# A change to a kernel

A Trainium2 kernel in raw Bass. Each change is traced through the code before it is run; then its result is given, and at the end why.

## The inputs

From the reference program:

~~~python
D_MODEL = 2048
BATCH = 1
SEQ = 256
DEPTH = 2
N_META = 16
CHUNK = 64
Q_BLOCK = 128
NORM_EPS = 1e-6
A_HEADS = 8
A_HEAD_DIM = 128
A_Q_RANK = 512
A_KV_RANK = 256
IDX_HEADS = 16
IDX_DIM = 64
TOPK_MAX = 256
TOPK_FRAC = 4
B_HEADS = 8
B_HEAD_DIM = 128
CONV_K = 4
C_HEADS = 8
C_QK_DIM = 256
C_V_DIM = 512
ROT_BASE = 10000.0
D_FF = -(-8 * D_MODEL // (3 * 256)) * 256
A_WIDTH = A_HEADS * A_HEAD_DIM
B_WIDTH = B_HEADS * B_HEAD_DIM
HY_IN_SIZES = (A_Q_RANK, A_KV_RANK, IDX_DIM, IDX_HEADS, 3 * B_WIDTH, B_WIDTH, B_HEADS, B_HEADS)
HY_IN_COLS = sum(HY_IN_SIZES)
C_QK_WIDTH = C_HEADS * C_QK_DIM
C_V_WIDTH = C_HEADS * C_V_DIM
RET_IN_SIZES = (C_QK_WIDTH, C_QK_WIDTH, C_V_WIDTH, C_V_WIDTH)
RET_IN_COLS = sum(RET_IN_SIZES)
N_EVEN = (DEPTH + 1) // 2
N_ODD = DEPTH // 2
kernel_name = 'hybrid_dsa_gdn_retention_trunk'
_drawn_inputs = setup_inputs
def setup_inputs(seed: int = 0) -> dict:
    key = jax.random.key(seed)
    keys = iter(jax.random.split(key, 32))
    f32 = jnp.float32
    def normal(shape, scale):
        return jax.random.normal(next(keys), shape, f32) * scale
    def gain(shape):
        return 1.0 + normal(shape, 0.02)
    ne, no = N_EVEN, N_ODD
    a_log = jnp.log(jax.random.uniform(next(keys), (ne, B_HEADS), f32, 1.0, 16.0))
    dt = jnp.exp(jax.random.uniform(next(keys), (ne, B_HEADS), f32,
                                    math.log(1e-3), math.log(1e-1)))
    return {
        'x': normal((BATCH, SEQ, D_MODEL), 1.0),
        'meta_tokens': normal((N_META, D_MODEL), 1.0),
        'mix_norm_pre': gain((DEPTH, D_MODEL)),
        'mix_norm_post': gain((DEPTH, D_MODEL)),
        'ffn_norm_pre': gain((DEPTH, D_MODEL)),
        'ffn_norm_post': gain((DEPTH, D_MODEL)),
        'hy_w_in': normal((ne, D_MODEL, HY_IN_COLS), D_MODEL ** -0.5),
        'dsa_q_norm': gain((ne, A_Q_RANK)),
        'dsa_w_uq': normal((ne, A_Q_RANK, A_WIDTH), A_Q_RANK ** -0.5),
        'dsa_w_qidx': normal((ne, A_Q_RANK, IDX_HEADS * IDX_DIM), A_Q_RANK ** -0.5),
        'dsa_kv_norm': gain((ne, A_KV_RANK)),
        'dsa_w_ukv': normal((ne, A_KV_RANK, 2 * A_WIDTH), A_KV_RANK ** -0.5),
        'dsa_kidx_norm': gain((ne, IDX_DIM)),
        'gdn_conv_w': normal((ne, CONV_K, 3 * B_WIDTH), CONV_K ** -0.5),
        'gdn_a_log': a_log,
        'gdn_dt_bias': dt + jnp.log(-jnp.expm1(-dt)),
        'gdn_o_norm': gain((ne, B_HEAD_DIM)),
        'hy_w_out': normal((ne, A_WIDTH + B_WIDTH, D_MODEL), (A_WIDTH + B_WIDTH) ** -0.5),
        'ret_w_in': normal((no, D_MODEL, RET_IN_COLS), D_MODEL ** -0.5),
        'ret_w_out': normal((no, C_V_WIDTH, D_MODEL), C_V_WIDTH ** -0.5),
        'ffn_w_gate': normal((DEPTH, D_MODEL, D_FF), D_MODEL ** -0.5),
        'ffn_w_up': normal((DEPTH, D_MODEL, D_FF), D_MODEL ** -0.5),
        'ffn_w_down': normal((DEPTH, D_FF, D_MODEL), D_FF ** -0.5),
    }
def setup_inputs(seed=0):
    import zlib
    import numpy as np
    out = dict(_drawn_inputs(seed))
    spreads = {}
    factors = {'ffn_norm_post': 2.968, 'dsa_kv_norm': 4.69, 'gdn_o_norm': 8.0}
    for name, (base, spread) in spreads.items():
        noise = np.random.default_rng([zlib.crc32(name.encode()), seed]).standard_normal(out[name].shape)
        drawn = base * np.exp(spread * noise) if base else spread * noise
        out[name] = jnp.asarray(drawn.astype(out[name].dtype))
    for name, factor in factors.items():
        out[name] = (out[name] * factor).astype(out[name].dtype)
    return out
~~~

## The kernel

This version passes the check below. Parts that the changes do not touch are left out, as marked.

~~~python
from contextlib import ExitStack
import numpy as np
import concourse.bass as bass
from concourse import mybir
F32 = mybir.dt.float32
F32R = mybir.dt.float32r
ACT = mybir.ActivationFunctionType
ALU = mybir.AluOpType
AX = mybir.AxisListType
P = 128
D = 2048
META = 16
SEQ = 256
T = META + SEQ
KC = D // P
DFF = 5632
HEADS = 8
EPS = 1e-6
BLK = [(0, 128), (128, 128), (256, 16)]
ROW = [(0, 128), (128, 256), (384, 272)]
# ... lines 21 to 23 left out
IDX_DIM = 64
CH = 91
NCH = 3
LP = CH * NCH
LEVELS = 7
WHOLE = 5
# ... lines 30 to 40 left out
    table, at = {}, [0, 0, 0]
# ... lines 42 to 50 left out
        at = [x + y for x, y in zip(at, sizes)]
# ... lines 52 to 97 left out
        self.sem, self.names = sem, names.split()
    def after(self, name, rnd=0):
        return rnd * len(self.names) + (self.names.index(name) + 1)
def trunk(nc, a, out):
    ctx = ExitStack()
    st = stage_table()
    with ctx:
        def sb(name, shape, dt=F32, c=ctx):
            return c.enter_context(nc.sbuf_tensor(name, shape, dt))
# ... lines 107 to 118 left out
        ones = sb("ones", [P, P])
        ident = sb("ident", [P, P])
        sq = sb("sq", [P, 2, T])
        r_pre = sb("r_pre", [P, T])
        r_post = sb("r_post", [P, T])
        r_col = sb("r_col", [P, 3])
        sq_sum = sb("sq_sum", [P, T])
        eps_col = sb("eps_col", [P, 2])
        scratch = sb("scratch", [P, 2])
# ... lines 128 to 133 stand in the diff
            cq_hi = sb("cq_hi", [P, 4, T], F32R, first)
# ... lines 135 to 141 stand in the diff
            widx0 = sb("widx0", [P, IDX_HEADS // 2], F32, first)
            fold = sb("fold", [P, 90], F32, first)
            fold_w = sb("fold_w", [P, 2, 16], F32, first)
            levels = sb("levels", [CH, LEVELS, CH], F32, first)
# ... lines 146 to 155 stand in the diff
            qkv = sb("qkv", [P, 3, LP], F32, first)
            gate = sb("gate", [P, T], F32, first)
            kq = sb("kq", [P, 4, LP], F32, first)
            dec = sb("dec", [P, LP], F32, first)
            state = sb("state", [P, P], F32, first)
            v_new = sb("v_new", [CH, NCH, P], F32, first)
            kd_last = sb("kd_last", [CH, NCH], F32, first)
# ... lines 163 to 169 left out
            gsel = dsa_s[0:HEADS, 0:2 * LP].rearrange("p (w t) -> p w t", w=2)
# ... lines 171 to 189 left out
        q_some = [gate[:, 0:2 * P], v_h[:, 1:3, :].rearrange("p c t -> p (c t)")]
        q_last = state[:, :]
        c1 = [0]
        lat = carve(c1, [P, 8, T])
        c2 = [0]
        at = carve(c2, [CH, NCH, CH])
        at_l = carve(c2, [CH, NCH, CH])
        qk = carve(c2, [CH, NCH, CH])
        tm = carve(c2, [CH, NCH, CH])
        tt = carve(c2, [CH, NCH, CH])
        ym = carve(c2, [CH, NCH, CH])
        kbg = carve(c2, [CH, NCH, P])
        kd = carve(c2, [CH, NCH, P])
        vb = carve(c2, [CH, NCH, P])
        wneg = carve(c2, [P, LP])
# ... lines 205 to 220 left out
        ps = ctx.enter_context(nc.psum_tensor("ps", [P, 8, 512], F32))
        BK_SUM, BK_D0, BK_D1, BK_0, BK_1, BK_2, BK_3 = 2, 2, 3, 4, 5, 6, 7
# ... lines 223 to 252 left out
        dots = sem("dots")
        relued = sem("relued")
        scored = sem("scored")
        packed = sem("packed")
        TV = Steps(sem("top_dve"), " ".join(f"m{i} r{i}" for i in range(TOPK // 8)) + " chosen")
        causal = sem("causal")
        bias_done = sem("bias_done")
        CV = Steps(sem("conv_dve"), "t00 t01 t02 t03 t10 t11 t12 t13 t20 t21 t22 t23")
        CA = Steps(sem("conv_act"), "silu0 silu1 silu2 gate")
        DP = Steps(sem("dsa_pe"), "logits vturned turned attended")
# ... lines 263 to 274 stand in the diff
        quarter_lo = sem("quarter_lo")
        GG = Steps(sem("gdn_pool"), " ".join(f"lev{i}" for i in range(1, WHOLE)))
        FP = Steps(sem("gate_pe"), "osum")
        FA = Steps(sem("gate_act"), "o ln rnorm y_hi")
        FV = Steps(sem("gate_dve"), "om0 om1 y_lo")
        RP = Steps(sem("ret_pe"), "vt0 vt1 vt2 vt3 scores o osum")
        RV = Steps(sem("ret_dve"), "s s2 recip gr y y_lo")
# ... lines 282 to 297 left out
        def halves(width):
            if width <= HALF_W:
                return [(slice(0, width), 2)]
            return [(slice(0, HALF_W), 1), (slice(HALF_W, width), 1)]
        @block.sync
        def _(sp):
            sp.dma_start(gains[:], a["gains"]).then_inc(gains_in, 16)
            sp.dma_start(raw[:, 0], a["w_latent"][0]).then_inc(piece_in[0], 16)
            for i in range(4):
                sp.dma_start(h[:, 4 * i:4 * i + 4, :], a["x_t"][:, 4 * i:4 * i + 4, :]).then_inc(h_in[i], 16)
                if i == 0:
                    sp.dma_start(ones[:], a["ones"]).then_inc(ones_in, 16)
                if i == 1:
                    sp.dma_start(raw[:, 1], a["w_latent"][1]).then_inc(piece_in[1], 16)
            sp.dma_start(ident[:], a["ident"]).then_inc(const_in, 16)
            sp.dma_start(lat_gain[:, :], a["lat_gain"]).then_inc(const_in, 16)
# ... lines 314 to 369 left out
            for k0, k1 in ((0, 4), (4, 8), (8, 12), (12, 14), (14, 16)):
                sp.wait_ge(h_ready, 3 * KC + k1)
                sp.dma_start(out[:, k0:k1, :], h[:, k0:k1, META:T]).then_inc(out_done, 16)
# ... lines 373 to 382 left out
        def _(pe):
            def mm(o, lhs, rhs, start, stop):
                return nc.tensor.matmul(o, lhs, rhs, start=start, stop=stop)
# ... lines 386 to 448 left out
            def fresh_pair(base, tile0, norm, t0):
                behind = 1 if norm else 10
                pe.wait_ge(lo_ready, 2 * base + 1)
                for k in range(KC + behind):
# ... lines 453 to 461 left out
                    if norm == 0 and k < KC:
                        half = fresh_lo(norm, k, t0)
                        if k in (7, KC - 1):
                            half.then_inc(products, 1)
# ... lines 466 to 471 left out
                    if norm and k < KC:
                        half = fresh_lo(norm, k, t0)
                        if k in (7, KC - 1):
                            half.then_inc(products, 1)
# ... lines 476 to 522 left out
            for _ in range(24):
                mm(ps[:, BK_2, 0:P], conv_acc[:, 2, 0:P], conv_acc[:, 2, 0:P], True, True)
# ... lines 525 to 528 left out
            def part(i, s, k0, k1, ahead=None, quarter=None):
# ... lines 530 to 533 left out
                elif k0 == 0:
                    open_tile(piece + s, tile + s)
                last = multiply(ps[:, s % 2, 0:T], s % 2, k0, k1 - k0, lambda k: x_hi[:, k0 + k],
                                lambda k: x_lo[:, k0 + k], k0 == 0, k1 == KC, piece=piece + s, ahead=ahead)
                if k1 == KC:
                    last.then_inc(products, 1)
            def index_pair(i, slot):
                for c in INDEX_AT.get((i, slot), ()) if isinstance(i, int) else ():
                    if c >= 2:
                        pe.wait_ge(relued, c - 1)
                    if i == 2:
# ... lines 545 to 558 stand in the diff
                        last.then_inc(dots, 1)
                    elif c == FOLD2:
                        pe.wait_ge(LV.sem, LV.after("widx"))
                        pe.wait_ge(relued, FOLD0)
                        for q in range(2):
                            last = mm(ps[0:16, bank, 0:T], fold_w[:, q, :], dsa_s[:, q * T:(q + 1) * T], q == 0, q == 1)
# ... lines 565 to 573 stand in the diff
                multiply(ps[:, 0, 0:T], 0, 0, 4, lambda k: cq_hi[:, k], lambda k: cq_lo[:, k]).then_inc(products, 1)
            def dsa_kv(i, bank=BK_D0):
                piece, _, tile, _ = dsa_at(i)
                open_tile(piece + 1, tile + 1)
                multiply(ps[:, 1, 0:T], 1, 0, 2, lambda k: ckv_hi[:, k, 0:T], lambda k: ckv_lo[:, k, 0:T]
                         ).then_inc(products, 1)
                multiply(ps[:, bank, 0:T], 1, 2, 2, lambda k: ckv_hi[:, k, 0:T], lambda k: ckv_lo[:, k, 0:T]
                         ).then_inc(products, 1)
            def dsa_vturn(i):
                pe.wait_ge(DA.sem, DA.after("probs", i))
                for b, (q0, n) in enumerate(BLK):
                    last = nc.tensor.transpose(ps[0:n, BK_D1, b * P:(b + 1) * P], p_t[:, q0:q0 + n], ident[:])
                last.then_inc(DP.sem, 1)
            def dsa_logits(i, g=None):
                if g is not None:
                    pe.wait_ge(GA.sem, GA.after("ln", g))
                pe.wait_ge(drained, dsa_at(i)[2] + 2)
                pe.wait_ge(DA.sem, DA.after("vt", i))
                for b, (q0, n) in enumerate(BLK):
                    keys = ROW[b][1]
                    o = ps[0:n, BK_D0, 128 * b:128 * b + keys] if b < 2 else ps[0:n, BK_D1, 0:keys]
                    last = mm(o, q_h[:, q0:q0 + n], k_h[:, 0:keys], True, True)
                last.then_inc(DP.sem, 1)
            def dsa_turn(i):
                dsa_vturn(i)
                for kb, (c0, qf, nq) in enumerate(TROW):
                    k0, nk = BLK[kb]
                    for b, (q0, n) in enumerate(BLK):
                        if b >= kb:
                            c = c0 + q0 - qf
                            last = nc.tensor.transpose(ps[0:nk, BK_D0, c:c + n],
                                                       dsa_s[0:n, ROW[b][0] + k0:ROW[b][0] + k0 + nk],
                                                       ident[0:n, 0:n])
# ... lines 607 to 615 left out
            def c(n):
                return slice(n * CH, (n + 1) * CH)
            def out_sum(i):
                pe.wait_ge(FA.sem, FA.after("o", i))
                mm(ps[:, BK_1, 0:T], ones[:], o_sq, True, True).then_inc(FP.sem, 1)
            def gdn_sums(i):
                pe.wait_ge(gdn_squared, i + 1)
                for w in range(2):
                    if isinstance(i, int) and i == 0:
                        last = mm(ps[:, BK_0 + w, 0:T], ones[:], kq[:, 2 + w, 0:T], True, True)
                    else:
                        last = mm(ps[:, BK_D0 + w, 0:T], ones[:], qk_sq[:, w], True, True)
                last.then_inc(gdn_summed, 1)
            def gdn_spread(i, f):
                pe.wait_ge(GV.sem, GV.after("select", i))
                mm(ps[:, BK_2, 0:LP + 1], ones_two[:], gsel_two[:, 0, :], True, True)
                mm(ps[:, BK_3, 0:LP + 1], ones_two[:], gsel_two[:, 1, :], True, True).then_inc(GP.sem, 1)
            def gdn_scores(i):
                pe.wait_ge(GV.sem, GV.after("kb", i))
                for n in range(NCH):
                    mm(ps[0:CH, BK_0, c(n)], kq[:, 0, c(n)], kq[:, 2, c(n)], True, True)
                for n in range(NCH):
                    last = mm(ps[0:CH, BK_1, c(n)], kq[:, 0, c(n)], kq[:, 1, c(n)], True, True)
                last.then_inc(GP.sem, 1)
            def gdn_turn(i):
                pe.wait_ge(GV.sem, GV.after("arg", i))
                pe.wait_ge(GA.sem, GA.after("decayed", i))
                pe.wait_ge(CA.sem, CA.after("silu2", i))
                for n in range(NCH):
                    nc.tensor.transpose(ps[0:CH, BK_2, n * P:(n + 1) * P], kq[:, 0, c(n)], ident[:])
                for n in range(NCH):
                    last = nc.tensor.transpose(ps[0:CH, BK_3, n * P:(n + 1) * P], qkv[:, 2, c(n)], ident[:])
                last.then_inc(GP.sem, 1)
            def gdn_tm0(i):
                pe.wait_ge(GV.sem, GV.after("tt0", i))
                for n in range(NCH):
                    last = nc.tensor.transpose(ps[0:CH, BK_0, c(n)], tt[:, n], ident[0:CH, 0:CH])
                last.then_inc(GP.sem, 1)
            def gdn_y_ready(i, l):
                if l < WHOLE:
                    pe.wait_ge(GG.sem, GG.after(f"lev{l}", i))
                if l == 1:
                    pe.wait_ge(GA.sem, GA.after("tm0", i))
                else:
# ... lines 660 to 667 stand in the diff
                    if l < WHOLE:
                        last = mm(ps[0:CH, BK_1, c(n)], at_l[:, n], tm[:, n], True, True)
                    else:
                        z, m = 1 << l, min(1 << l, CH - (1 << l))
                        last = mm(ps[0:m, BK_1, n * z:n * z + z], at[0:z, n, z:z + m], tm[0:z, n, 0:z], True, True)
                last.then_inc(GP.sem, 1)
            def gdn_z(i, l, ready=True):
                if ready:
                    gdn_z_ready(i, l)
                if l >= WHOLE:
                    z, m = 1 << l, min(1 << l, CH - (1 << l))
                    low = slice(z, z + m)
                    if l < LEVELS - 1:
                        for n in range(NCH):
                            last = mm(ps[0:m, BK_0, n * z:n * z + z], tt[low, n, low], ym[low, n, 0:z], True, True)
                        last.then_inc(GP.sem, 1)
                    for n in range(NCH):
# ... lines 685 to 696 stand in the diff
                for n in range(NCH):
                    last = mm(ps[:, BK_1, c(n)], kbg[:, n], tt[:, n], True, True)
                last.then_inc(GP.sem, 1)
            def gdn_v(i, n):
                if n:
                    pe.wait_ge(GV.sem, GV.after(f"s{n - 1}", i))
                mv = mm(ps[0:CH, BK_3, n * P:(n + 1) * P], tt[:, n], vb[:, n], True, n == 0)
                if n:
                    if n == 1:
                        pe.wait_ge(GA.sem, GA.after("w", i))
                    mv = mm(ps[0:CH, BK_3, n * P:(n + 1) * P], wneg[:, c(n)], state[:], False, True)
                mv.then_inc(GP.sem, 1)
            def gdn_o(i, n):
                pe.wait_ge(GA.sem, GA.after(f"vn{n}", i))
                if n:
                    mm(ps[:, BK_0, c(n)], state[:], kq[:, 3, c(n)], True, False)
                if n < NCH - 1:
                    mm(ps[:, BK_2, 0:P], kd[:, n], v_new[:, n], True, True).then_inc(GP.sem, 1)
                last = mm(ps[:, BK_0, c(n)], v_new[:, n], qk[:, n], n == 0, True)
                if n == NCH - 1:
                    last.then_inc(GP.sem, 1)
            def mixer_body(i, g, f, d):
                first = isinstance(i, int) and i == 1
                if d is not None:
# ... lines 721 to 723 left out
                    dsa_kv(d, BK_0)
                elif f is not None:
# ... lines 726 to 743 left out
                early = 12 if isinstance(i, int) else 8
                part(i, 0, 6, early)
# ... lines 746 to 822 left out
            mm(ps[:, BK_1, 0:T], ones[:], q_index[:, 6], True, True).then_inc(LP_.sem, 1)
# ... lines 824 to 975 left out
            def ret_round(i, norm=None):
# ... lines 977 to 991 left out
                for kb, (c0, q0, nq) in enumerate(RROW):
                    k0, nk = BLK[kb]
# ... lines 994 to 1013 left out
                mm(ps[:, BK_2, 0:SEQ], ones[:], ret_sq[:, 0], True, True).then_inc(RP.sem, 1)
# ... lines 1015 to 1025 left out
        def _(act):
            def split_hi(nth, width, piece, signals, step=1, parts=(0, 1)):
                if 0 in parts:
                    act.wait_ge(piece_in[piece % 2], 16 * nth)
                for b, (cut, count) in enumerate(halves(width)):
# ... lines 1031 to 1034 left out
                    nc.scalar.activation(w_hi[:, piece % 2, cut], raw[:, piece % 2, cut],
                                         ACT.Copy).then_inc(hi_ready, count)
# ... lines 1037 to 1132 left out
            def split_head(i, s, parts=(0, 1)):
                piece, sig, _, loads = head_at(i)
                w = 4 * P if s == 4 and not (isinstance(i, int) and i < LAG - 1) else FULL
                for p in parts:
# ... lines 1137 to 1145 left out
                    nc.scalar.activation(w_hi[:, s % 2, cut], raw[:, s % 2, cut], ACT.Copy).then_inc(hi_ready, count)
# ... lines 1147 to 1164 left out
            nc.scalar.activation(q_index[:, 0:7], lat[:, 0:7], ACT.Square).then_inc(LA.sem, 1)
# ... lines 1166 to 1172 left out
            nc.scalar.activation(cq_hi[:], lat[:, 0:4], ACT.Copy).then_inc(LA.sem, 1)
            act.wait_ge(LV.sem, LV.after("norm_kv"))
            nc.scalar.activation(ckv_hi[:, :, 0:T], lat[:, 4:6], ACT.Copy).then_inc(LA.sem, 1)
            split_head(0, 3)
            split_head(0, 4)
            def take_index(t):
                act.wait_ge(products, INDEX_Q[1] + t + 1)
                act.wait_ge(drained, INDEX_Q[2] + t)
                nc.scalar.activation(q_index[:, t], ps[:, t % 2, 0:T], ACT.Copy).then_inc(drained, 1)
# ... lines 1182 to 1198 left out
            def index_pair(i, slot):
                for c in INDEX_AT.get((i, slot), ()) if isinstance(i, int) else ():
                    bank, at0 = BK_D0 + c % 2, T * (c % 2)
                    act.wait_ge(dots, c + 1)
                    if c == FOLD0:
                        nc.scalar.activation(p_t[0:64, 0:P], ps[0:64, bank, 0:P], ACT.Copy).then_inc(relued, 1)
                    elif c == FOLD2:
                        nc.scalar.activation(p_t[64:80, 0:T], ps[0:16, bank, 0:T], ACT.Copy).then_inc(relued, 1)
                    else:
                        keys = P if c < LAST2 else T if c < FOLD0 else 2 * P
# ... lines 1209 to 1212 left out
            def silu(i, s, g):
                act.wait_ge(CV.sem, CV.after(f"t{s}3", i))
                if g is not None:
                    if s < 2:
                        act.wait_ge(GV.sem, GV.after("kq", g))
                    else:
                        act.wait_ge(GP.sem, GP.after("turned", g))
# ... lines 1220 to 1225 left out
            def dsa_vt(i, bank=BK_D0):
                act.wait_ge(products, dsa_at(i)[1] + 3)
                nc.scalar.activation(p_t[:, 0:T], ps[:, bank, 0:T], ACT.Copy).then_inc(DA.sem, 1)
            def dsa_values(i):
                act.wait_ge(DP.sem, DP.after("vturned", i))
                nc.scalar.activation(v_h[:, 0:2].rearrange("p b t -> p (b t)"), ps[:, BK_D1, 0:2 * P], ACT.Copy)
                nc.scalar.activation(v_h[0:16, 2], ps[0:16, BK_D1, 2 * P:3 * P], ACT.Copy).then_inc(DA.sem, 1)
            def dsa_exp(i):
                act.wait_ge(DV.sem, DV.after("maxed", i))
                for b, (q0, n) in enumerate(BLK):
                    c0, keys = ROW[b]
                    last = nc.scalar.activation(dsa_s[0:n, c0:c0 + keys], dsa_s[0:n, c0:c0 + keys], ACT.Exp,
                                                bias=mx[0:n, b:b + 1], accum_out=rs[0:n, b:b + 1])
                last.then_inc(DA.sem, 1)
            def dsa_probs(i):
                act.wait_ge(DV.sem, DV.after("recips", i))
                for b, (q0, n) in enumerate(BLK):
                    c0, keys = ROW[b]
                    last = nc.scalar.activation(dsa_s[0:n, c0:c0 + keys], dsa_s[0:n, c0:c0 + keys], ACT.Copy,
                                                scale=rinv[0:n, b:b + 1])
                last.then_inc(DA.sem, 1)
            def dsa_turned(i):
                act.wait_ge(DP.sem, DP.after("turned", i))
                nc.scalar.activation(p_t[:, 0:416], ps[:, BK_D0, 0:416], ACT.Copy)
                nc.scalar.activation(p_t[0:16, 416:432], ps[0:16, BK_D0, 416:432], ACT.Copy).then_inc(DA.sem, 1)
            def dsa_y(i):
                act.wait_ge(DP.sem, DP.after("attended", i))
                apart()
                nc.scalar.activation(y_hi[:, ds1(i), :], ps[:, BK_D1, 0:T], ACT.Copy).then_inc(DA.sem, 1)
            def gdn_square(i):
                act.wait_ge(CA.sem, CA.after("silu1", i))
                to = kq[:, 2:4, 0:T] if isinstance(i, int) and i == 0 else qk_sq
                nc.scalar.activation(to, qkv[:, 0:2, 0:T], ACT.Square).then_inc(gdn_squared, 1)
            def gdn_ln(i):
                act.wait_ge(gdn_summed, i + 1)
                bank = BK_0 if isinstance(i, int) and i == 0 else BK_D0
                nc.scalar.activation(kq[:, 2:4, 0:T], ps[:, bank:bank + 2, 0:T], ACT.Ln, bias=eps_col[:, 0:1]
                                     ).then_inc(GA.sem, 1)
            def gdn_rnorm(i):
                act.wait_ge(GA.sem, GA.after("ln", i))
                nc.scalar.activation(kq[:, 2:4, 0:T], kq[:, 2:4, 0:T], ACT.Exp, scale=-0.5).then_inc(GA.sem, 1)
            def gdn_decayed(i):
                act.wait_ge(GP.sem, GP.after("spread", i))
                nc.scalar.activation(dec[:], ps[:, BK_2, 0:LP], ACT.Exp).then_inc(GA.sem, 1)
            def gdn_decmat(i):
                act.wait_ge(GV.sem, GV.after("arg", i))
                nc.scalar.activation(kd_last[:], kd_last[:], ACT.Exp)
                nc.scalar.activation(at_l, at_l, ACT.Exp).then_inc(GA.sem, 1)
            def gdn_tm0(i):
                act.wait_ge(GP.sem, GP.after("tm0", i))
# ... lines 1276 to 1281 stand in the diff
                    nc.scalar.activation(ym[z:z + m, :, 0:z],
                                         ps[0:m, BK_1, 0:NCH * z].rearrange("p (n t) -> p n t", n=NCH), ACT.Copy
                                         ).then_inc(GA.sem, 1)
                    return
                nc.scalar.activation(ym.rearrange("p n t -> p (n t)"), ps[0:CH, BK_1, 0:LP], ACT.Copy
                                     ).then_inc(GA.sem, 1)
            def gdn_w(i):
                act.wait_ge(GP.sem, GP.after("w", i))
                nc.scalar.activation(wneg, ps[:, BK_1, 0:LP], ACT.Copy, scale=-1.0).then_inc(GA.sem, 1)
            def gdn_v(i, n):
                act.wait_ge(GP.sem, GP.after(f"v{n}", i))
                nc.scalar.activation(v_new[:, n], ps[0:CH, BK_3, n * P:(n + 1) * P], ACT.Copy).then_inc(GA.sem, 1)
            def out_take(i):
                act.wait_ge(GP.sem, GP.after("o2", i))
                if not (isinstance(i, int) and i == 0):
                    act.wait_ge(FV.sem, FV.after("y_lo", i - 1))
                nc.scalar.activation(o_m, ps[:, BK_0, 0:T], ACT.Copy, scale=lat_gain[:, 7:8])
                nc.scalar.activation(o_sq, ps[:, BK_0, 0:T], ACT.Square).then_inc(FA.sem, 1)
# ... lines 1300 to 1306 left out
            def out_y(i):
                act.wait_ge(FV.sem, FV.after("om1", i))
                apart()
                nc.scalar.activation(y_hi[:, ds1(i + HEADS), :], o_m, ACT.Copy).then_inc(FA.sem, 1)
            def mixer_body(i, g, f, d):
# ... lines 1312 to 1317 left out
                if d is not None:
# ... lines 1319 to 1321 left out
                    nc.scalar.activation(w_hi[:, 0, 0:4 * P], raw[:, 0, 0:4 * P], ACT.Copy).then_inc(quarter_hi, 1)
                    nc.scalar.activation(w_hi[:, 0, 4 * P:8 * P], raw[:, 0, 4 * P:8 * P], ACT.Copy
# ... lines 1324 to 1327 left out
                if d is not None:
                    dsa_vt(d, BK_0)
# ... lines 1330 to 1527 left out
            def ret_y(i):
                act.wait_ge(RV.sem, RV.after("y", i))
                apart()
                nc.scalar.activation(mid_hi[:, bass.ds(i * 4 * SEQ, 4 * SEQ)],
                                     ret_sq[:].rearrange("p j t -> p (j t)"), ACT.Copy).then_inc(RA.sem, 1)
# ... lines 1533 to 1585 left out
        def _(dve):
            V = nc.vector
            def split_lo(slot, width, piece, start=0, end=2):
                for b, (cut, count) in enumerate(halves(width)):
                    if start <= b < end:
                        dve.wait_ge(hi_ready, 2 * piece + b + 1)
                        V.tensor_tensor(w_lo[:, slot, cut], raw[:, slot, cut], w_hi[:, slot, cut],
                                        ALU.subtract).then_inc(lo_ready, count)
# ... lines 1594 to 1638 left out
            def x_low(norm, k):
                t0 = FROM[norm]
                dve.wait_ge(x_hi_ready, KC * (norm // 2) + k + 1)
                V.scalar_tensor_tensor(x_lo[:, ds1(k), t0:T], h[:, ds1(k), t0:T], gains[:, norm, ds1(k)],
                                       x_hi[:, ds1(k), t0:T], ALU.mult, ALU.subtract).then_inc(x_lo_ready, 1)
            def scale(norm, k0, k1):
                t0 = FROM[norm]
                r = ps[:, BK_3, t0:T].unsqueeze(1).to_broadcast([P, k1 - k0, T - t0])
                V.tensor_tensor(u[:, k0:k1, t0:T], u[:, k0:k1, t0:T], r, ALU.mult).then_inc(scaled, k1 - k0)
            def residual(norm, k0, k1):
                t0 = FROM[norm]
                dve.wait_ge(scaled, KC * (norm // 2) + k1)
                V.tensor_tensor(h[:, k0:k1, t0:T], h[:, k0:k1, t0:T], u[:, k0:k1, t0:T], ALU.add
                                ).then_inc(h_ready, k1 - k0)
# ... lines 1653 to 1672 left out
            for q in range(8):
# ... lines 1674 to 1676 left out
                V.tensor_tensor(lat[:, q], ps[:, q % 2 if q > 1 else BK_0 + q, 0:T], r_pre[:], ALU.mult
                                ).then_inc(drained, 1)
            def split_lo_part(i, s, parts):
                piece = head_at(i)[0]
                w = 4 * P if s == 4 and not (isinstance(i, int) and i < LAG - 1) else FULL
                for p in parts:
# ... lines 1683 to 1688 left out
                    cut = slice(p * w // 4, (p + 1) * w // 4)
                    done = V.tensor_tensor(w_lo[:, s % 2, cut], raw[:, s % 2, cut], w_hi[:, s % 2, cut],
                                           ALU.subtract)
# ... lines 1692 to 1710 left out
                        V.tensor_scalar(conv_acc[:, s], conv_in[:, s, 0:T], conv_w[:, ds1(i), s, 0:1], None,
                                        ALU.mult).then_inc(CV.sem, 1)
                    else:
                        dve.wait_ge(CV.sem, CV.after(f"t{s}{k - 1}", i))
                        V.scalar_tensor_tensor(conv_acc[:, s], conv_in[:, s, k:k + T], conv_w[:, ds1(i), s, k:k + 1],
                                               conv_acc[:, s], ALU.mult, ALU.add).then_inc(CV.sem, 1)
            split_lo_part(0, 1, range(4))
# ... lines 1718 to 1724 stand in the diff
                            fold[0:16, 16:24].unsqueeze(2).to_broadcast([16, 8, 16]), ALU.mult).then_inc(LV.sem, 1)
            dve.wait_ge(LA.sem, LA.after("rooted"))
            V.reciprocal(kq[:, 1:4, 0:T], kq[:, 1:4, 0:T]).then_inc(LV.sem, 1)
            take_tile(0, 0)
            split_lo_part(0, 2, range(4))
            dve.wait_ge(LV.sem, LV.after("recip"))
            for k in range(4):
# ... lines 1732 to 1738 stand in the diff
            last.then_inc(LV.sem, 1)
            dve.wait_ge(LA.sem, LA.after("hi_kv"))
            V.tensor_tensor(cq_lo[:], lat[:, 0:4], cq_hi[:], ALU.subtract)
            V.tensor_tensor(ckv_lo[:, :, 0:T], lat[:, 4:6], ckv_hi[:, :, 0:T], ALU.subtract).then_inc(LV.sem, 1)
            take_tile(0, 1)
            split_lo_part(0, 3, range(4))
            take_tile(0, 2)
            split_lo_part(0, 4, range(4))
            V.tensor_copy(gsel[:, 0, 0:T], lat[64:64 + HEADS, 7])
            V.tensor_copy(gb8[:, 1, 0:T], lat[32:32 + HEADS, 7]).then_inc(LV.sem, 1)
# ... lines 1749 to 1759 left out
            dve.wait_ge(LV.sem, LV.after("one"))
# ... lines 1761 to 1770 left out
            for n in range(NCH):
                c = slice(n * CH, (n + 1) * CH)
                V.tensor_tensor_scan(gb8[:, 0, c], ones[0:HEADS, 0:CH], gsel[:, 0, c], 0.0, ALU.mult, ALU.add
                                     ).then_inc(LV.sem, 1)
            dve.wait_ge(LV.sem, LV.after("scan2"))
            V.tensor_copy(gb_two[0:HEADS, :, 0:LP], gb8[:]).then_inc(LV.sem, 1)
            dve.wait_ge(LV.sem, LV.after("two_hi"))
            V.tensor_tensor(gb_two[32:32 + HEADS, :, 0:LP], gb8[:], gb_two[0:HEADS, :, 0:LP], ALU.subtract
                            ).then_inc(LV.sem, 1)
            dve.wait_ge(LP_.sem, LP_.after("index_w"))
            w_scale = (IDX_HEADS * IDX_DIM) ** -0.5
# ... lines 1782 to 1790 left out
            def index_pair(i, slot):
                if not isinstance(i, int):
                    return
                for c in INDEX_AT.get((i, slot), ()):
# ... lines 1795 to 1797 left out
                    keys = P if c < LAST2 else 2 * P
# ... lines 1799 to 1833 left out
            def dsa_score(i):
                dve.wait_ge(DP.sem, DP.after("logits", i))
                for b, (q0, n) in enumerate(BLK):
                    c0, keys = ROW[b]
# ... lines 1838 to 1842 left out
                for b, (q0, n) in enumerate(BLK):
                    c0, keys = ROW[b]
# ... lines 1845 to 1858 left out
            def bank(b):
                return ps[0:CH, b, 0:LP].rearrange("p (n t) -> p n t", n=NCH)
            def rows(b):
                return ps[0:CH, b, 0:NCH * P].rearrange("p (n t) -> p n t", n=NCH)
            def gdn_select(i):
                V.tensor_scalar(gsel_two[:], gb_two[:], pick[:, ds1(i)], None, ALU.mult).then_inc(GV.sem, 1)
            def gdn_kq(i):
                dve.wait_ge(GA.sem, GA.after("rnorm", i))
                V.tensor_tensor(kq[:, 0, 0:T], qkv[:, 1, 0:T], kq[:, 3, 0:T], ALU.mult)
                V.scalar_tensor_tensor(kq[:, 1, 0:T], qkv[:, 0, 0:T], P ** -0.5, kq[:, 2, 0:T], ALU.mult, ALU.mult
                                       ).then_inc(GV.sem, 1)
            def gdn_kb(i):
                dve.wait_ge(GV.sem, GV.after("kq", i))
                dve.wait_ge(GA.sem, GA.after("decayed", i))
                V.tensor_tensor(kq[:, 2], kq[:, 0], ps[:, BK_3, 0:LP], ALU.mult)
                V.tensor_tensor(kq[:, 3], kq[:, 1], dec[:], ALU.mult).then_inc(GV.sem, 1)
            def gdn_arg(i):
                for n in range(NCH):
                    V.tensor_scalar(at_l[:, n], ps[0:CH, BK_2, n * CH:(n + 1) * CH], cols[:, 0, n, ds1(i)], 0.0,
                                    ALU.subtract, ALU.min)
                V.tensor_tensor(kd_last[:].unsqueeze(2), bank(BK_2)[:, :, CH - 1:CH], cols[:, 0, :, ds1(i)],
                                ALU.subtract).then_inc(GV.sem, 1)
            def gdn_mask(i):
                dve.wait_ge(GA.sem, GA.after("decmat", i))
                V.tensor_tensor(at_l, at_l, each(upto[:]), ALU.mult).then_inc(GV.sem, 1)
            def gdn_mats(i):
                dve.wait_ge(GP.sem, GP.after("scores", i))
                dve.wait_ge(GV.sem, GV.after("masked", i))
                V.tensor_tensor(at, bank(BK_0), at_l, ALU.mult)
                V.tensor_tensor(qk, bank(BK_1), at_l, ALU.mult).then_inc(GV.sem, 1)
            def gdn_rows(i):
                dve.wait_ge(GP.sem, GP.after("turned", i))
                V.tensor_tensor(kbg, rows(BK_2), over(cols[:, 3, :, ds1(i)], P), ALU.mult)
                V.tensor_tensor(kd, rows(BK_2), over(kd_last[:].unsqueeze(2), P), ALU.mult)
                V.tensor_tensor(vb, rows(BK_3), over(cols[:, 1, :, ds1(i)], P), ALU.mult).then_inc(GV.sem, 1)
            def gdn_tt0(i):
                dve.wait_ge(GV.sem, GV.after("mats", i))
                V.tensor_tensor(at_l, at, each(levels[:, 0]), ALU.mult).then_inc(GV.sem, 1)
                dve.wait_ge(GV.sem, GV.after("at0", i))
                V.tensor_tensor(tt, each(ident[0:CH, 0:CH]), at_l, ALU.subtract).then_inc(GV.sem, 1)
            def gdn_level(i, l):
                if l >= WHOLE:
                    z, m = 1 << l, min(1 << l, CH - (1 << l))
                    if l < LEVELS - 1:
                        dve.wait_ge(GP.sem, GP.after(f"z{l}", i))
                        V.tensor_scalar(tm[z:z + m, :, 0:z],
                                        ps[0:m, BK_0, 0:NCH * z].rearrange("p (n t) -> p n t", n=NCH), -1.0, None,
                                        ALU.mult).then_inc(GV.sem, 1)
                    dve.wait_ge(GP.sem, GP.after(f"zt{l}", i))
                    V.tensor_scalar(tt[0:z, :, z:z + m],
# ... lines 1909 to 1919 stand in the diff
                    V.tensor_copy(state[:], ps[:, BK_2, 0:P]).then_inc(GV.sem, 1)
                else:
                    V.scalar_tensor_tensor(state[:], state[:], dec[:, (n + 1) * CH - 1:(n + 1) * CH],
                                           ps[:, BK_2, 0:P], ALU.mult, ALU.add).then_inc(GV.sem, 1)
            def out_gate(i):
                dve.wait_ge(FA.sem, FA.after("rnorm", i))
                V.tensor_tensor(o_m, o_m, o_sq, ALU.mult).then_inc(FV.sem, 1)
# ... lines 1927 to 1929 left out
            def out_y(i):
                dve.wait_ge(FA.sem, FA.after("y_hi", i))
                V.tensor_tensor(y_lo[:, ds1(i + HEADS), :], o_m, y_hi[:, ds1(i + HEADS), :], ALU.subtract
                                ).then_inc(FV.sem, 1)
            def mixer_body(i, g, f, d):
                first = isinstance(i, int) and i == 1
                if d is not None:
# ... lines 1937 to 1940 left out
                    V.tensor_tensor(w_lo[:, 0, 0:4 * P], raw[:, 0, 0:4 * P], w_hi[:, 0, 0:4 * P], ALU.subtract
                                    ).then_inc(quarter_lo, 1)
                    dve.wait_ge(hi_ready, 2 * dsa_at(d)[0] + 5)
                    V.tensor_tensor(w_lo[:, 0, 4 * P:8 * P], raw[:, 0, 4 * P:8 * P], w_hi[:, 0, 4 * P:8 * P],
                                    ALU.subtract).then_inc(lo_ready, 1)
                    dsa_lo(d, 2, FULL, 1)
                if first:
                    gdn_select(g)
                    dve.wait_ge(LP_.sem, LP_.after("columns"))
                    V.tensor_copy(cols[:, 0:2].rearrange("p a n t -> p (a n t)"),
                                  ps[0:CH, BK_2, 0:2 * NCH * HEADS]).then_inc(LV.sem, 1)
# ... lines 1952 to 2108 left out
            def ffn(layer, norm):
                t0 = FROM[norm]
                w = T - t0
                for half in range(2):
# ... lines 2113 to 2116 left out
                    def body(i, last):
                        for s in range(2):
# ... lines 2119 to 2137 left out
                            V.tensor_tensor(mid_lo[:, bass.ds(j * w, w)], ffn_m[:, s, 0:w],
                                            mid_hi[:, bass.ds(j * w, w)], ALU.subtract).then_inc(mid_lo_ready, 1)
# ... lines 2140 to 2151 left out
            def ret_finish(i):
# ... lines 2153 to 2164 left out
                V.tensor_tensor(mid_lo[:, bass.ds(i * 4 * SEQ, 4 * SEQ)], ret_sq[:].rearrange("p j t -> p (j t)"),
                                mid_hi[:, bass.ds(i * 4 * SEQ, 4 * SEQ)], ALU.subtract).then_inc(RV.sem, 1)
            def ret_round(i):
                first = isinstance(i, int) and i == 0
                for s in range(12):
# ... lines 2170 to 2179 left out
                    if s in (0, 2):
                        if s == 2:
                            dve.wait_ge(RG.sem, RG.after("q", i))
                        elif not first:
# ... lines 2184 to 2186 left out
                    elif s in (1, 3):
# ... lines 2188 to 2190 left out
                    elif s < 8:
# ... lines 2192 to 2216 left out
            for k0, k1, k2 in ((0, 4, 8), (4, 8, 12), (8, 12, 14), (12, 14, 16)):
                if k1 == 12:
                    dve.wait_ge(weighed, 4)
                scale(7, k1, k2)
                residual(7, k0, k1)
            residual(7, 14, KC)
        @block.gpsimd
        def _(pool):
            G = nc.gpsimd
            G.memset(eps_col[:, 0:1], EPS)
            G.memset(eps_col[:, 1:2], 1.0)
            G.memset(scratch[:], 1.0)
            G.memset(conv_in[:, :, 0:3], 0.0)
            G.memset(qkv[:, :, T:LP], 0.0)
# ... lines 2231 to 2236 stand in the diff
            G.memset(bias[0:64, 0:P], 0.0)
            G.memset(gsel[:, :, T:LP], 0.0).then_inc(cleared, 1)
            for t in range(8):
                pool.wait_ge(drained, INDEX_Q[2] + t + 1)
                G.tensor_copy(q_some[t // 4][:, 64 * (t % 4):64 * (t % 4) + 64], q_index[:, t, 64:P]).then_inc(packed, 1)
                G.tensor_copy(q_last[:, 16 * t:16 * t + 16], q_index[:, t, 2 * P:T]).then_inc(packed, 1)
            def hide_folded():
                pool.wait_ge(relued, FOLD2 + 1)
                G.affine_select(out=p_t[0:64, 0:P], in_=p_t[0:64, 0:P], pattern=[[-1, P]], compare_op=ALU.is_ge,
                                fill=NONCAUSAL, base=64, channel_multiplier=1).then_inc(causal, 1)
                pool.wait_ge(causal, 1)
                G.affine_select(out=p_t[0:80, 0:T], in_=p_t[0:80, 0:T], pattern=[[-1, T]], compare_op=ALU.is_ge,
                                fill=NONCAUSAL, base=2 * P - 64, channel_multiplier=1).then_inc(causal, 1)
            def hide_later(b):
# ... lines 2251 to 2253 left out
                G.affine_select(out=acc, in_=acc, pattern=[[-1, ROW[b][1]]], compare_op=ALU.is_ge, fill=NONCAUSAL,
                                base=q0, channel_multiplier=1).then_inc(causal, 1)
            def finish_bias(b):
# ... lines 2257 to 2259 left out
                G.affine_select(out=acc, in_=acc, pattern=[[-1, ROW[b][1]]], compare_op=ALU.is_ge, fill=MASKED,
                                base=q0, channel_multiplier=1).then_inc(bias_done, 1)
            def level(i, l):
                if l == 1:
                    pool.wait_ge(GV.sem, GV.after("tt0", i))
                else:
                    pool.wait_ge(GP.sem, GP.after(f"y{l - 1}", i))
                G.tensor_tensor(at_l, at, levels[:, l].unsqueeze(1).to_broadcast([CH, NCH, CH]), ALU.mult
                                ).then_inc(GG.sem, 1)
            for l in range(1, WHOLE):
# ... lines 2270 to 2274 left out
            for l in range(1, WHOLE):
# ... lines 2276 to 2279 left out
            with pool.Fori(2, HEADS) as i:
                for l in range(1, WHOLE):
                    level(i, l)
            def square_sum(norm):
                t0 = FROM[norm]
                def add(k, slot):
                    pool.wait_ge(squared, KC * norm + k + 1)
                    if isinstance(k, int) and k == 0:
                        G.tensor_copy(sq_sum[:, t0:T], sq[:, slot, t0:T]).then_inc(summed, 1)
# ... lines 2289 to 2302 left out
            with pool.Fori(0, HEADS) as i:
                for s, (dst, t0) in enumerate(((q_rot, META), (k_rot, 0))):
                    pool.wait_ge(drained, tile0 + 12 * i + 2 * s + 2)
                    G.tensor_tensor(dst[:, 0], rot_a[:, 0, t0:T], dst[:, 0], ALU.subtract)
                    G.tensor_tensor(dst[:, 1], rot_a[:, 1, t0:T], dst[:, 1], ALU.add).then_inc(RG.sem, 1)
                pool.wait_ge(RA.sem, RA.after("osq", i))
                G.tensor_tensor(ret_sq[:, 0:2], ret_sq[:, 0:2], ret_sq[:, 2:4], ALU.add).then_inc(RG.sem, 1)
                pool.wait_ge(RG.sem, RG.after("pair", i))
                G.tensor_tensor(ret_sq[:, 0], ret_sq[:, 0], ret_sq[:, 1], ALU.add).then_inc(RG.sem, 1)
# ... lines 2312 to 2376 left out
    for (c0, q0, nq), (k0, nk) in zip(RROW, BLK):
# ... lines 2378 to 2392 left out
~~~

## The check

Each version is built for the chip and then run in the instruction-level simulator with its race detector on. The run must end, and the outputs must be finite and agree with the reference within bounds. A version can fail by a data race, a semaphore race, a deadlock, NaN or inf, wrong values, a read of memory that it has not written, or a refusal by the build. The simulator fills memory that was never written with NaN and refuses most reads of bytes that still belong to an earlier tile. The race detector takes semaphore waits and drains, with what follows from them, as order. Queue order serves between TensorE's matmuls and transposes, except in the row-tile case below; on another engine it does not order a compute instruction's write after an earlier compute instruction's read, whatever the distance. It also counts as data races, when nothing orders them, two engines on one PSUM bank and 32-partition quadrant, reads included; two matmuls from different row tiles of one tiling mode into one bank and quadrant; and two Pool instructions in which different Q7 cores both read or both write the same 16 partitions, the cores being counted from each operand's start partition. A wait on an engine's compute instruction covers its earlier compute instructions. Most reads of SBUF or PSUM bytes last written under another tensor's name are refused, padding included.

## Change 1, to the kernel above

~~~diff
--- before.py
+++ after.py
@@ -128,6 +128,8 @@
         flat = u[:, :, :].rearrange("p c t -> p (c t)")
         with ExitStack() as early:
             q_index = sb("q_index", [P, 8, T], F32, early)
+            sb("between", [P, 6, T], F32, early)
+            kidx_half = sb("kidx_half", [P, 2, T], F32, early)
         with ExitStack() as first:
             y_hi = sb("y_hi", [P, KC, T], F32R, first)
             y_lo = sb("y_lo", [P, KC, T], F32R, first)
@@ -135,7 +137,6 @@
             cq_lo = sb("cq_lo", [P, 4, T], F32R, first)
             ckv_hi = sb("ckv_hi", [P, 2, T], F32R, first)
             ckv_lo = sb("ckv_lo", [P, 2, T], F32R, first)
-            kidx = sb("kidx", [P, T], F32, first)
             bias = sb("bias", [P, ROWS_W], F32, first)
             lat_gain = sb("lat_gain", [P, 8], F32, first)
             widx = sb("widx", [P, IDX_HEADS], F32, first)
@@ -146,10 +147,10 @@
             upto = sb("upto", [CH, CH], F32, first)
             conv_w = sb("conv_w", [P, HEADS, 3, 4], F32, first)
             decay8 = sb("decay8", [HEADS, 4], F32, first)
-            gb_two = sb("gb_two", [32 + HEADS, 2, LP + 1], F32R, first)
-            gsel_two = sb("gsel_two", [32 + HEADS, 2, LP + 1], F32R, first)
-            ones_two = sb("ones_two", [32 + HEADS, P], F32R, first)
-            pick = sb("pick", [32 + HEADS, HEADS], F32, first)
+            gb_two = sb("gb_two", [P, 2, LP + 1], F32R, first)
+            gsel_two = sb("gsel_two", [P, 2, LP + 1], F32R, first)
+            ones_two = sb("ones_two", [P, P], F32R, first)
+            pick = sb("pick", [P, HEADS], F32, first)
             cols = sb("cols", [CH, 4, NCH, HEADS], F32, first)
             conv_in = sb("conv_in", [P, 3, 3 + T], F32, first)
             conv_acc = sb("conv_acc", [P, 3, T], F32, first)
@@ -263,12 +264,12 @@
         DV = Steps(sem("dsa_dve"), "scored maxed recips y_lo")
         DA = Steps(sem("dsa_act"), "vt exped probs values turned y_hi")
         GP = Steps(sem("gdn_pe"), "spread scores turned tm0 "
-                   + " ".join(f"y{i} z{i} zt{i}" for i in range(1, LEVELS - 1))
-                   + f" y{LEVELS - 1} zt{LEVELS - 1} w v0 k0 v1 k1 v2 o2")
+                   + " ".join(f"y{i} z{i} t{i}" for i in range(1, WHOLE))
+                   + " y5 z5 zt5 y6 zt6 w v0 k0 v1 k1 v2 o2")
         GA = Steps(sem("gdn_act"), "ln rnorm decayed decmat tm0 "
-                   + " ".join(f"y{i}" for i in range(1, LEVELS)) + " w vn0 vn1 vn2")
+                   + " ".join(f"y{i} tt{i}" for i in range(1, WHOLE)) + " y5 y6 w vn0 vn1 vn2")
         GV = Steps(sem("gdn_dve"), "select kq kb arg masked mats at0 tt0 rows "
-                   + " ".join(f"tm{i} tt{i}" for i in range(1, LEVELS - 1)) + f" tt{LEVELS - 1} s0 s1")
+                   + " ".join(f"tm{i}" for i in range(1, WHOLE)) + " tm5 tt5 tt6 s0 s1")
         gdn_squared = sem("gdn_squared")
         gdn_summed = sem("gdn_summed")
         quarter_hi = sem("quarter_hi")
@@ -545,14 +546,13 @@
                         pe.wait_ge(GA.sem, GA.after("ln", 1))
                     bank = BK_D0 + c % 2
                     if c < FOLD0:
-                        half = slice(IDX_DIM * (c % 2), IDX_DIM * (c % 2) + IDX_DIM)
                         if c < LAST2:
-                            o, q, keys = ps[:, bank, 0:P], q_some[c // 4][half, c // 2 % 2 * P:c // 2 % 2 * P + P], P
+                            o, q, keys = ps[:, bank, 0:P], q_some[c // 4][:, c // 2 % 2 * P:c // 2 % 2 * P + P], P
                             pe.wait_ge(packed, 4 * (c // 2) + 4)
                         else:
-                            o, q, keys = ps[:, bank, 0:T], q_last[half, :], T
+                            o, q, keys = ps[:, bank, 0:T], q_last, T
                             pe.wait_ge(packed, 16)
-                        mm(o, q, kidx[half, 0:keys], True, True).then_inc(dots, 1)
+                        mm(o, q, kidx_half[:, c % 2, 0:keys], True, True).then_inc(dots, 1)
                     elif c == FOLD0:
                         pe.wait_ge(scored, scored_after(LAST2 - 1))
                         last = mm(ps[0:64, bank, 0:P], fold[:, 26:90], v_h[:, 0, :], True, True)
@@ -565,9 +565,8 @@
                         last.then_inc(dots, 1)
                     else:
                         n_head = c - FULL1
-                        half = slice(IDX_DIM * (n_head % 2), IDX_DIM * (n_head % 2) + IDX_DIM)
-                        mm(ps[:, bank, 0:2 * P], q_index[half, n_head // 2, P:2 * P], kidx[half, 0:2 * P], True, True
-                           ).then_inc(dots, 1)
+                        mm(ps[:, bank, 0:2 * P], q_index[:, n_head // 2, P:2 * P], kidx_half[:, n_head % 2, 0:2 * P],
+                           True, True).then_inc(dots, 1)
             def dsa_q(i):
                 piece, _, tile, _ = dsa_at(i)
                 open_tile(piece, tile)
@@ -660,8 +659,20 @@
                     pe.wait_ge(GV.sem, GV.after(f"tm{l - 1}", i))
             def gdn_z_ready(i, l):
                 pe.wait_ge(GA.sem, GA.after(f"y{l}", i))
-                pe.wait_ge(GV.sem, GV.after(f"tt{l - 1}" if l > 1 else "rows", i))
+                if l > WHOLE:
+                    pe.wait_ge(GV.sem, GV.after(f"tt{l - 1}", i))
+                elif l == 1:
+                    pe.wait_ge(GV.sem, GV.after("tt0", i))
+            def gdn_t(i, l):
+                if l == 1:
+                    pe.wait_ge(GV.sem, GV.after("rows", i))
+                pe.wait_ge(GV.sem, GV.after(f"tm{l}", i))
+                for n in range(NCH):
+                    last = nc.tensor.transpose(ps[0:CH, BK_2, c(n)], tm[:, n], ident[0:CH, 0:CH])
+                last.then_inc(GP.sem, 1)
             def gdn_y(i, l, ready=True):
+                if 1 < l <= WHOLE:
+                    gdn_t(i, l - 1)
                 if ready:
                     gdn_y_ready(i, l)
                 for n in range(NCH):
@@ -685,12 +696,8 @@
                         last = mm(ps[0:z, BK_2, n * m:n * m + m], ym[low, n, 0:z], tt[low, n, low], True, True)
                     last.then_inc(GP.sem, 1)
                     return
-                if l < LEVELS - 1:
-                    for n in range(NCH):
-                        last = mm(ps[0:CH, BK_0, c(n)], tt[:, n], ym[:, n], True, True)
-                    last.then_inc(GP.sem, 1)
                 for n in range(NCH):
-                    last = mm(ps[0:CH, BK_2, c(n)], ym[:, n], tt[:, n], True, True)
+                    last = mm(ps[0:CH, BK_0, c(n)], tt[:, n], ym[:, n], True, True)
                 last.then_inc(GP.sem, 1)
             def gdn_w(i):
                 pe.wait_ge(GV.sem, GV.after(f"tt{LEVELS - 1}", i))
@@ -1276,6 +1283,10 @@
                 nc.scalar.activation(tm.rearrange("p n t -> p (n t)"), ps[0:CH, BK_0, 0:LP], ACT.Copy
                                      ).then_inc(GA.sem, 1)
             def gdn_y(i, l):
+                if 1 < l <= WHOLE:
+                    act.wait_ge(GP.sem, GP.after(f"t{l - 1}", i))
+                    nc.scalar.activation(tt.rearrange("p n t -> p (n t)"), ps[0:CH, BK_2, 0:LP], ACT.Copy
+                                         ).then_inc(GA.sem, 1)
                 act.wait_ge(GP.sem, GP.after(f"y{l}", i))
                 if l >= WHOLE:
                     z, m = 1 << l, min(1 << l, CH - (1 << l))
@@ -1718,7 +1729,7 @@
             dve.wait_ge(const_in, CONSTS0)
             for r in (0, 32):
                 V.tensor_copy(pick[r:r + HEADS, :], ident[r:r + HEADS, r:r + HEADS])
-            V.tensor_copy(ones_two[:], ones[0:32 + HEADS, :])
+            V.tensor_copy(ones_two[:], ones[:])
             dve.wait_ge(drained, 8)
             V.tensor_tensor(v_h[0:16, 1, :].rearrange("p (m q) -> p m q", m=8),
                             lat[0:16, 7, 2 * P:T].unsqueeze(1).to_broadcast([16, 8, 16]),
@@ -1732,7 +1743,10 @@
                 last = V.scalar_tensor_tensor(lat[:, k], lat[:, k], lat_gain[:, k:k + 1], kq[:, 1, 0:T],
                                               ALU.mult, ALU.mult)
             last.then_inc(LV.sem, 1)
-            V.scalar_tensor_tensor(kidx[:], lat[:, 6], lat_gain[:, 6:7], kq[:, 3, 0:T], ALU.mult, ALU.mult)
+            for q in range(2):
+                half = slice(IDX_DIM * q, IDX_DIM * q + IDX_DIM)
+                V.scalar_tensor_tensor(kidx_half[half, q], lat[half, 6], lat_gain[half, 6:7], kq[half, 3, 0:T],
+                                       ALU.mult, ALU.mult)
             for k in range(4, 6):
                 last = V.scalar_tensor_tensor(lat[:, k], lat[:, k], lat_gain[:, k:k + 1], kq[:, 2, 0:T],
                                               ALU.mult, ALU.mult)
@@ -1909,11 +1923,8 @@
                                     ps[0:z, BK_2, 0:NCH * m].rearrange("p (n t) -> p n t", n=NCH), -1.0, None,
                                     ALU.mult).then_inc(GV.sem, 1)
                     return
-                if l < LEVELS - 1:
-                    dve.wait_ge(GP.sem, GP.after(f"z{l}", i))
-                    V.tensor_tensor(tm, tm, bank(BK_0), ALU.subtract).then_inc(GV.sem, 1)
-                dve.wait_ge(GP.sem, GP.after(f"zt{l}", i))
-                V.tensor_tensor(tt, tt, bank(BK_2), ALU.subtract).then_inc(GV.sem, 1)
+                dve.wait_ge(GP.sem, GP.after(f"z{l}", i))
+                V.tensor_tensor(tm, tm, bank(BK_0), ALU.subtract).then_inc(GV.sem, 1)
             def gdn_state(i, n):
                 dve.wait_ge(GP.sem, GP.after(f"k{n}", i))
                 if n == 0:
@@ -2231,6 +2242,7 @@
             G.memset(kq[:, 0:2, T:LP], 0.0)
             G.memset(gb8[:, :, T:LP], 0.0)
             G.memset(conv_acc[:, 2, 0:P], 0.0)
+            G.memset(kidx_half[:], 0.0)
             G.memset(gb_two[:].bitcast(F32), 0.0)
             G.memset(pick[:], 0.0)
             G.memset(p_t[0:64, P:T], NONCAUSAL)
~~~

### Trace

1. The hunks, in order.
- Allocation: `between` [P,6,T] and `kidx_half` [P,2,T] join `q_index` in the `early` stack, and `kidx` leaves `first`.
- `gb_two`, `gsel_two`, `ones_two` and `pick` grow from 40 to 128 partitions.
- Step names of `GP`, `GA` and `GV` are renumbered.
- PE `index_pair`: both kinds of score matmul contract over 128 partitions against `kidx_half`.
- PE GDN: `gdn_z_ready` changes, `gdn_t` is new (BK_2), `gdn_y` calls it, and the `zt` matmuls below WHOLE go.
- ACT `gdn_y`: a copy from BK_2 into `tt` for l = 2..5.
- DVE: `ones_two` is copied from all of `ones`, `kidx_half` is written in two halves, and `gdn_level` below 5 loses its `tt` update.
- Pool: a memset of `kidx_half`.

2. Where does `kidx_half` lie, and who else owns those bytes? `early` closes before `first` opens, so `y_hi` reuses the bytes. Per partition, `q_index` is 8·272·4 = 8704 B, `between` 6528 B and `kidx_half` 2176 B, together 17408 B. `y_hi` is 16·272·4 = 17408 B. So `q_index` lies under `y_hi` slots 0..7, `between` under 8..13, and `kidx_half` under 14 and 15.
Slots 14 and 15 are written by `y_hi[:, ds1(i + HEADS), :]` at i = 6 and 7. The index passes run only for integer rounds named in `INDEX_AT`, and must finish before the first DSA head uses `bias`. The lines with the round schedule are left out. ACT's `index_pair` has `act.wait_ge(dots, c + 1)` for each pass, and ACT is also the writer of `y_hi`, so the later write is ordered behind the PE reads. Early gated heads (slots 8 and up) land in `between`, which nothing reads.
Space does not grow: `y_hi` already needs the whole region, and `kidx` gives back 1088 B.

3. Who writes `kidx_half` before the first read? `G.memset(kidx_half[:], 0.0)` covers all of it, then DVE fills partitions 0..63 of slot 0 and 64..127 of slot 1.
Is the memset ordered before the DVE write? It stands before `.then_inc(cleared, 1)`. The DVE wait on `cleared` is not printed. `G.memset(pick[:], 0.0)` is in the same Pool run and comes after the new memset, while `V.tensor_copy(pick[r:r + HEADS, :], ...)` precedes the `kidx_half` write on DVE. The pick pair needs an order in the passing version for values as well as for the race detector, and a wait that covers the later memset covers the earlier one.
PE readers: `pe.wait_ge(packed, ...)` depends on `drained` from `take_index`, hence on `products` from multiplies of `cq_lo`. DVE writes `cq_lo` after `kidx_half`, so both writers are covered.

4. Are the DVE operands legal? For q = 1 all of `lat[half, 6]`, `lat_gain[half, 6:7]`, `kq[half, 3]` and the output start at partition 64. The Trainium skill's VectorE page warns of two SBUF inputs starting in different quadrants; here they share quadrant 2, so no such instruction arises.

5. Do the scores stay the same? Old: rows 64·(c%2)..+64 of q against the same rows of `kidx`. New: all 128 rows against `kidx_half[:, c % 2]`, which is zero in the other half. The q rows must be finite: `q_some` and `q_last` are copied over all partitions from `q_index[:, t, ...]`. The last pass reads `q_last` = `state[:, :]`, 8·16 = 128 columns, all filled. Samples: c = 0 uses slot 0, c = 3 slot 1, and FULL1 + 1 slot 1, as the old half. The product is unchanged.

6. The 128-partition spread. `gb_two` is memset whole, pad column included; `pick` is memset whole; `gsel_two` is written whole by `gdn_select`; `ones_two` is written whole from `ones`. Rows outside 0..7 and 32..39 are 0 times 0, so the matmul adds zeros. Stationary [128,128] and moving [128,274] fit one bank. Partition growth costs no bytes per partition.

7. Do the renamed steps match the increments? PE: spread, scores, turned, tm0; y1 z1; `gdn_y(2)` gives t1 then y2; z2; t2 y3 z3; t3 y4 z4; `gdn_y(5)` gives t4 then y5; z5 zt5; y6 zt6; w v0 k0 v1 k1 v2 o2. That is the `GP` list of 28.
ACT: ln rnorm decayed decmat tm0, y1, tt1 y2, tt2 y3, tt3 y4, tt4 y5, y6, w and three vn: 19, matching `GA`.
DVE: nine names through rows, tm1..tm4, tm5 tt5, tt6, s0 s1: 18, matching `GV`.

8. First trip, l = 1. `gdn_y` waits for `lev1` and GA tm0. `gdn_z_ready(1)` waits for y1 and now `tt0`, not `rows`. Does dropping `rows` expose a bank? z1 writes BK_0, last read by ACT at tm0 (waited) and by DVE in `gdn_mats` (before tt0). `gdn_rows` reads BK_2 and BK_3, which z1 leaves alone. BK_2 is next written by `gdn_t(1)`, which waits `rows` and then `tm1`. Covered.

9. Middle trip, l = 3. `gdn_t(2)` waits tm2, transposes `tm` into BK_2 and increments t2. Was BK_2 free? ACT read it for tt1, and the PE waited y2 in `gdn_z_ready(2)`, a later ACT step than tt1.
ACT waits t2 and overwrites `tt`. Its last reader was z2, earlier on PE than t2, and PSUM writes land in issue order by the Trainium skill's PSUM page; in any case a wait on t2 covers z2.
y3 reads `tm` and writes BK_1, whose previous reader, ACT y2, was waited. ACT then writes `ym`, last read by z2. z3 waits y3, which covers tt2, the fresh `tt`; BK_0 was released by tm2. DVE waits z3 and updates `tm`, whose readers t2 and y3 precede z3. Its own read of tm2's result is also ordered through PE.

10. Last trips. `gdn_y(5)` runs `gdn_t(4)`, and y5 comes after tt4 on ACT. For l = 5, `gdn_z_ready` waits only GA y5: it covers tt4 and so the BK_2 reader before zt5 writes BK_2. BK_0 before z5 is released by tm4, waited in `gdn_t(4)`. Do the row tile at partition 32 and the K = 91 transposes meet in BK_2? ACT's y5 stands between them.
DVE then writes `tt[0:32, :, 32:64]` after zt5, behind the ACT copy. l = 6 waits GV tt5, still present, and `gdn_w` waits `tt6`.

11. Could it deadlock? ACT's wait for t{l-1} needs tm{l-1}, which y{l} already needed. The PE wait for tm stood in `gdn_y_ready` immediately after. DVE has only lost waits, and `rows` precedes tm1 on DVE. No new cycle forms. Calls with `ready=False` sit in lines left out; `gdn_t` carries its own waits.

12. Is the new `tt` right? Old: tt − ymᵀ·tt is the transpose of tm − ttᵀ·ym. The new code transposes the finished `tm` with `ident[0:CH, 0:CH]`, as `gdn_tm0` relates the two. A whole-`tt` copy sets every block, including `tt[low, n, low]` for l = 5 and 6. Values agree to rounding.

13. Weighing. No fault is met in the printed lines. The riskiest access is the ACT overwrite of `tt` and BK_2's reuse, closed by `act.wait_ge(GP.sem, GP.after(f"t{l - 1}", i))` and by `pe.wait_ge(GA.sem, GA.after(f"y{l}", i))`. What remains is the unprinted round schedule for `y_hi` slots 14 and 15. The forecast is a pass.

Verdict before the run: it passes the check (chance of passing: 87 in 100).

### Result

The version passed the check.

## Why change 1 passed

A near version failed with a data race:

~~~text
RaceCondition: Serialization hazard (Pool instruction with Q7 core 4 writing SBUF partitions 64-79 then Pool instruction with Q7 core 0 writing SBUF partitions 64-79): the earlier instruction is Pool instruction #12 and engine Pool is only synchronized with Pool instructions through #4 when the current instruction issues; two Q7 cores both reading, or both writing, the same 16 SBUF partitions at the same time can corrupt data and hang the Pool engine (seen on trn2 hardware). Make the Pool engine wait for the earlier instruction's completion before it issues the current one.
Earlier instruction:
[cut]
~~~

From that version to this one:

~~~diff
--- before.py
+++ after.py
@@ -2243,6 +2243,5 @@
             G.memset(gb8[:, :, T:LP], 0.0)
             G.memset(conv_acc[:, 2, 0:P], 0.0)
-            for q in range(2):
-                G.memset(kidx_half[IDX_DIM * (1 - q):IDX_DIM * (2 - q), q], 0.0)
+            G.memset(kidx_half[:], 0.0)
             G.memset(gb_two[:].bitcast(F32), 0.0)
             G.memset(pick[:], 0.0)
~~~

The place most easily broken is the zeroing of `kidx_half`. `conv_acc` and `gb_two` are cleared over all 128 partitions from partition 0, and every other printed operand in that Pool run starts there too. The change's `G.memset(kidx_half[:], 0.0)` also starts at 0, so core k again writes 16k to 16k+15 and each core follows only itself on its partitions.

The near version's loop, at q = 0, cleared `kidx_half[64:128, 0]`. The cores are counted from that start, so core 0 wrote partitions 64-79. The message reports core 4 writing 64-79 earlier, as a memset starting at partition 0 does, with Pool synchronized only through #4 while the earlier instruction is #12. The pair is cut; likely it is `G.memset(conv_acc[:, 2, 0:P], 0.0)` and the q = 0 memset. The buffers differ: the rule, in the check and the message, concerns partitions.

The full memset also zeroes the halves that DVE then fills, so that pair needs an order. The wait on `cleared` is not printed, but the run reported no race. In the GDN part, the ACT overwrite of `tt` waits for `t{l - 1}`, issued after the last matmul that read the old `tt`.

On a chip. No chip run of this version is shown, and a pass in the simulator leaves that open.

The trace in hindsight. The forecast was right. The GDN trace in steps 7 to 10 holds: the counts 28, 19 and 18 recount, and the waits cover BK_0, BK_2 and `tt`. The risk that the near version shows was missed: step 3 orders the new memset against DVE and PE, but no step counts Pool's cores against the neighbouring memsets. Step 5 is false in "The last pass reads `q_last`": passes from `LAST2` up to `FOLD0` read it, and those counted from `FULL1` read `q_index`. Steps 2, 3 and 11 leaned on left-out lines (round schedule, DVE's wait on `cleared`, the `ready=False` calls); for the simulator the passing run settles these.

To carry over. When a change adds a Pool memset, count the Q7 cores from its operand's start partition and compare with every other Pool instruction not separated from it by a wait or drain that covers the earlier one's completion, even when the buffers differ.
